# A change to a kernel

A Trainium2 kernel in Tile. Each change is traced through the code before it is run; then its result is given, and at the end why.

## The inputs

From the reference program:

~~~python
D_MODEL = 1024
BATCH = 1
SEQ = 256
DEPTH = 2
CHUNK = 64
N_A_LAYERS = DEPTH // 2
N_B_LAYERS = DEPTH - N_A_LAYERS
A_HEADS = 8
A_KEY_DIM = 128
A_VAL_DIM = D_MODEL // A_HEADS
A_FORGET_DIM = A_HEADS * A_KEY_DIM
A_IN_DIM = 2 * A_FORGET_DIM + 2 * D_MODEL
B_HEADS = 16
B_HEAD_DIM = D_MODEL // B_HEADS
B_DIM = B_HEADS * B_HEAD_DIM
B_PAST_CHUNKS = 8
B_BAND = (B_PAST_CHUNKS + 1) * CHUNK
REL_CLIP = 256
N_REL = REL_CLIP + CHUNK
FFN_DIM = -(-8 * D_MODEL // (3 * 256)) * 256
NORM_EPS = 1e-6
N_MOD = 6
MASK_VALUE = -1e30
MIN_FORGET = 1e-30
DEPTH_2 = 1
N_MIXERS = 4
N_HEADS = 16
GROUP_HEADS = N_HEADS // N_MIXERS
HEAD_DIM = D_MODEL // N_HEADS
GROUP_WIDTH = GROUP_HEADS * HEAD_DIM
MOBA_BLOCK = 256
MOBA_TOPK = 3
NSA_KV_HEADS = 1
NSA_CMP_LEN = 32
NSA_CMP_STRIDE = 16
NSA_CMP_HIDDEN = 2 * HEAD_DIM
NSA_SEL_BLOCK = 64
NSA_SEL_TOPN = 16
NSA_WINDOW = 512
DIFF_QK_DIM = HEAD_DIM // 2
SWA_KV_HEADS = 2
SWA_WINDOW = 128
D_FF = 4 * D_MODEL
CONV_WIDTH = 3
Q_BLOCK = 128
def setup_inputs(seed=0):
    out = dict(first_inputs(seed))
    for name, value in second_inputs(seed + 1).items():
        if name != "x":
            out[name + "_2"] = value
    return out
def setup_inputs(seed=0):
    import zlib
    import numpy as np
    out = dict(_drawn_inputs(seed))
    spreads = {}
    factors = {'norm_mix': 6.692,
     'norm_ffn': 4.598,
     'a_out_norm': 8.0,
     'kv_norm': 8.0,
     'kv_mod_b': 3.176,
     'attn_post_norm_2': 3.529,
     'ffn_pre_norm_2': 3.439,
     'ffn_post_norm_2': 52.672,
     'nsa_cmp_pos_k_2': 54.129,
     'nsa_cmp_b1_k_2': 200.0,
     'nsa_cmp_b1_v_2': 50.388,
     'diff_lambda_q1_2': 6.335,
     'diff_lambda_k1_2': 3.244,
     'diff_lambda_q2_2': 6.954,
     'diff_lambda_k2_2': 4.731,
     'diff_subln_2': 4.637,
     'swa_sinks_2': 117.296,
     'ffn_conv_b_2': 24.36,
     'nsa_cmp_w1_k_2': 3.253,
     'nsa_cmp_w2_k_2': 3.364,
     'nsa_cmp_pos_v_2': 6.331}
    for name, (base, spread) in spreads.items():
        noise = np.random.default_rng([zlib.crc32(name.encode()), seed]).standard_normal(out[name].shape)
        drawn = base * np.exp(spread * noise) if base else spread * noise
        out[name] = jnp.asarray(drawn.astype(out[name].dtype))
    for name, factor in factors.items():
        out[name] = (out[name] * factor).astype(out[name].dtype)
    return out
~~~

## The kernel

This version passes the check below. Parts that the changes do not touch are left out, as marked.

~~~python
import math
from contextlib import ExitStack
import numpy as np
import concourse.bass as bass
import concourse.tile as tile
from concourse import mybir
from concourse._compat import with_exitstack
F32 = mybir.dt.float32
F32R = mybir.dt.float32r
I32 = mybir.dt.int32
AF = mybir.ActivationFunctionType
OP = mybir.AluOpType
AX = mybir.AxisListType
P = 128
D = 1024
KT = 8
S = 256
# ... lines 18 to 20 left out
MASKED = -1e30
LEVELS = (64, 32, 16, 8, 4, 2, 1)
# ... lines 23 to 26 left out
RAW_BUFS = 7
WT_BUFS = 4
AHEAD = 2
UNIT = 1088
B2_ORDER = """
u50 sca u60 u51 u52 nq0 u53 ab:0 cx nq1 h0 h1 sc:0 col ex:0 u61 h2 h3 dq0 c0 fi:0 sc:1 c1 dq1 ex:1 c2 ab:2
fi:1 c3 dk0 tr:0 sc:2 ex:2 c4 dk1 sc:3 fi:2 c5 dv0 ab:4 tr:1 pv:0 dv1 pv:1 c6 ex:3 sq0 sc:4 tr:2 ne0 fi:3 ab:5
sq1 ex:4 sk0 ey:4 tr:3 ab:6 sc:5 fi:4 sk1 pv:2 pv:3 mi:4 ab:7 ex:5 mq0 ey:5 tr:4 fi:5 r0 sc:6 mq1 ex:6 fi:6
mi:5 sc:7 pv:4 mk0 mk1 ab:8 tr:5 ne1 no:4 ex:7 mv0 fi:7 pv:5 sc:8 tr:6 mv1 tr:7 no:5 r1 ab:9 ex:8 fi:8 P0 pv:6
sc:9 r3 P1 pv:7 tr:8 P2 ex:9 fi:9 P3 pv:8 tr:9 P4 P5 pv:9 r2 P6
"""
L1_ORDER = """
u0 v0 v1 y20 u1 u2 y21 u3 y22 v2 u4 ka0 u5 kb0 u6 u7 q2 u8 u9 ka1 qa0 y30 kb1 qb0 qa1 sc0 qb1 sc1 y31 y32 z2
ex0 ex1 ka2 fi0 sc2 v3 fi1 tr0 y33 y34 sc3 ex2 kb2 tr1 y35 fi2 y36 qa2 qb2 pv0 qa3 sc4 y37 qb3 sc5 ka3 ex4 q3
y40 y41 ex3 v4 pv1 y42 fi3 kb3 v5 ex5 tr2 sc6 fi4 tr3 pv2 fi5 ex6 sc7 tr4 y43 pv3 fi6 ex7 y44 fi7 v6 y45 v7
# ... lines 42 to 55 stand in the diff
    t = np.arange(P)[None, :]
    ident = np.eye(P, dtype=np.float32)
# ... lines 58 to 72 stand in the diff
        pair.append((si // (2 * h) == ti // (2 * h)) & (si % (2 * h) < h) & (ti % (2 * h) >= h))
    pair.append(si == ti)
    pair = np.concatenate(pair, 1).astype(np.int32)
    q = np.arange(P)[:, None]
    k = np.arange(S)[None, :]
    dist0 = q - k[:, :P]
    dist1 = q + P - k
    dist = np.concatenate([dist0, dist1], 1).astype(np.float32)
    causal = np.where(dist >= 0, dist, -MASKED).astype(np.float32)
    window = np.where((dist >= 0) & (dist < 128), dist, -MASKED).astype(np.float32)
    slopes = _slopes(1)
    end = np.arange(15) * 16 + 31
    tok = np.arange(2)[None, :, None] * P + np.arange(P)[:, None, None]
    ok = (end[None, None, :] <= tok)
    cb = np.zeros((P, 2, 2, 2, 15), np.float32)
    for e in range(2):
        for p in range(2):
            b = (-slopes[2 * p + e] * (tok - end).astype(np.float32)).astype(np.float32)
            cb[:, e, p] = np.where(ok, b, MASKED)
# ... lines 92 to 98 stand in the diff
class Unit:
    def __init__(self, k, w, pieces, raw=False):
        self.k, self.w, self.pieces, self.raw_only = k, w, pieces, raw
        self.raw = self.hi = self.lo = None
class Step:
    def __init__(self, fn, units=(), cost=1.0):
        self.fn, self.units, self.cost, self.before = fn, list(units), cost, None
def weave(main, side, start=0.0, end=1.0):
    if not side:
        return list(main)
# ... lines 109 to 118 left out
    out.extend(side[j:])
    return out
@with_exitstack
def kernel_body(ctx: ExitStack, tc: tile.TileContext, x, c, mod_w, mod_b, norm_mix, norm_ffn,
                      ffn_w_in, ffn_w_out, a_w_in, a_w_out, a_lb, a_out_norm, kv_norm, kv_mod_w,
                      kv_mod_b, kv_w, b_w_q, b_w_o, b_rel_bias, final_norm, attn_pre_norm_2,
                      attn_post_norm_2, ffn_pre_norm_2, ffn_post_norm_2, w_in_2, w_out_2,
                      nsa_cmp_pos_k_2, nsa_cmp_w1_k_2, nsa_cmp_b1_k_2, nsa_cmp_w2_k_2,
# ... lines 127 to 133 stand in the diff
    big = ctx.enter_context(tc.tile_pool(name="big", bufs=1))
    wts = ctx.enter_context(tc.tile_pool(name="wts", bufs=1))
    wk = ctx.enter_context(tc.tile_pool(name="wk", bufs=2))
    phase = {}
    ps = ctx.enter_context(tc.tile_pool(name="ps", bufs=1, space=bass.MemoryType.PSUM))
    ctx.enter_context(tc.manual_schedule())
    def slot(i, dt=F32, w=2048):
        return big.tile([P, w], dt, name=f"s{i}", tag=f"s{i}", bufs=1)
    def bank(tag="b", bufs=3):
        return ps.tile([P, 512], F32, name="pb_" + tag, tag=tag, bufs=bufs)
    def acc_bank():
        return bank("acc", 4)
# ... lines 146 to 150 left out
    def ph(w, name, bufs=2, dt=F32, tag=None):
        return phase["p"].tile([P, w], dt, name=name, tag=tag or name, bufs=bufs)
    def small(w, name, bufs=2, dt=F32):
        return wk.tile([P, w], dt, name=name, tag=name, bufs=bufs)
# ... lines 155 to 157 left out
    state = {"pos": 0, "dma": 0, "conv": 0, "conv_w": 0, "used_w": 0, "look": -1, "late": None}
    consumed = []
    def emit_dma(u):
        u.raw = wts.tile([P, UNIT], F32, name="w_raw", tag="w_raw", bufs=RAW_BUFS)[:, :u.k * u.w]
        u.raw = u.raw.rearrange("p (k w) -> p k w", k=u.k)
        for c0, w, ap, *pr in u.pieces:
            p0, p1 = pr or (0, P)
            SY.dma_start(u.raw[p0:p1, :, c0:c0 + w], ap)
    def emit_conv(u):
        n = u.k * u.w
        hi = wts.tile([P, UNIT], F32R, name="w_hi", tag="w_hi", bufs=WT_BUFS)[:, :n]
        lo = wts.tile([P, UNIT], F32R, name="w_lo", tag="w_lo", bufs=WT_BUFS)[:, :n]
        raw = u.raw.rearrange("p k w -> p (k w)")
        SC.copy(hi, raw)
        if state["late"] is None:
            DV.tensor_sub(lo, raw, hi.bitcast(F32))
        else:
            state["late"].append((lo, raw, hi.bitcast(F32)))
        u.hi = hi.rearrange("p (k w) -> p k w", k=u.k)
        u.lo = lo.rearrange("p (k w) -> p k w", k=u.k)
# ... lines 178 to 199 left out
    def run(steps):
        for st in steps:
# ... lines 202 to 204 left out
        for st in steps:
# ... lines 206 to 213 left out
            for i, u in enumerate(st.units):
# ... lines 215 to 218 left out
    def unit_A(w, r0, c0, k=4, width=256):
        ap = w[r0:r0 + k * P, c0:c0 + width].rearrange("(k p) m -> p k m", p=P)
        return Unit(k, width, [(0, width, ap)])
    def unit_row(w, r0):
        ap = w[r0:r0 + P, :].rearrange("(k p) m -> p k m", p=P)
        return Unit(1, D, [(0, D, ap)])
    def unit_gemv(w, r0, c0):
        ap = w[r0:r0 + P, c0:c0 + D].rearrange("(k p) m -> p k m", p=P)
        return Unit(1, D, [(0, D, ap)], raw=True)
    def mm3(o, whi, wlo, xhi, xlo, start, stop):
        PE.matmul(o, lhsT=whi, rhs=xhi, start=start, stop=False, skip_group_check=True)
        PE.matmul(o, lhsT=whi, rhs=xlo, start=False, stop=False, skip_group_check=True)
        PE.matmul(o, lhsT=wlo, rhs=xhi, start=False, stop=stop, skip_group_check=True)
    def lin_A(w, c0, act, evac, alloc=bank):
        box = {}
        def half(i, u):
            if i == 0:
                box["p"] = alloc()
            p = box["p"]
            xhi, xlo = act()
            for k in range(4):
                for m in range(2):
                    mm3(p[:, 256 * m:256 * m + 256], u.hi[:, k, P * m:P * m + P], u.lo[:, k, P * m:P * m + P],
                        xhi[:, 4 * i + k], xlo[:, 4 * i + k], i == 0 and k == 0 and m == 0, i == 1 and k == 3)
            if i == 1:
                evac(p)
        return [Step(lambda u: half(0, u), [unit_A(w, 0, c0)], 2.6),
                Step(lambda u: half(1, u), [unit_A(w, 512, c0)], 2.6)]
    def lin_B(w, c0, act, evac):
        box = {}
        def quarter(i, u):
            if i == 0:
                box["p"] = [acc_bank(), acc_bank()]
# ... lines 252 to 264 left out
    def out_proj(w, ks, operand, evac, nlast=2):
        box = {}
        def first(i, u):
            if i == 0:
                box["a"] = [acc_bank() for _ in range(4)]
            hi, lo = operand(ks[i])
            acc_pairs(box["a"], u, hi, lo, range(4), i == 0, False)
        n0 = len(ks) - nlast
        def last(*us):
            for j in range(4):
                for i, u in enumerate(us, n0):
                    hi, lo = operand(ks[i])
                    acc_pairs(box["a"], u, hi, lo, [j], False, i == len(ks) - 1)
                evac(j, box["a"][j])
        st = [Step(lambda u, i=i: first(i, u), [unit_row(w, P * ks[i])], 2.6) for i in range(n0)]
        st.append(Step(last, [unit_row(w, P * k) for k in ks[n0:]], 2.6 * nlast))
        return st
    early = cst.tile([P, 256], F32, name="early")
    ident, mean_d = early[:, 0:128], early[:, 128:256]
# ... lines 284 to 328 left out
    def vcol(n):
        o, r, _ = VB[n]
# ... lines 331 to 361 left out
        GP.dma_start(sinks_b, bass.AP(tensor=swa_sinks_2.tensor, offset=swa_sinks_2.offset, ap=[[0, P], [1, 4]]))
# ... lines 363 to 366 left out
        DV.tensor_scalar(ca, ca, 1.0, None, op0=OP.add)
# ... lines 368 to 370 left out
    def square(src, w=512):
        sq = small(512, "sq", 3)
        SC.activation(sq[:, :w], src, AF.Square)
        return sq
    def x_sum(b):
        sq = small(512, "sq", 3)
# ... lines 377 to 381 left out
        SC.activation(m, m, AF.Ln, bias=epsc, scale=1.0 / D)
        SC.activation(m, m, AF.Exp, scale=-0.5)
# ... lines 384 to 400 left out
    def stat_mm(st, sq, j, n=4):
# ... lines 402 to 404 left out
    def rstd_of(st, w=256, name="rstd", bufs=2):
        r = small(512, name, bufs)[:, :w]
        SC.activation(r, st, AF.Ln, bias=epsc, scale=1.0)
        SC.activation(r, r, AF.Exp, scale=-0.5)
# ... lines 409 to 428 left out
        DV.tensor_scalar(sinks_8, sinks_b, 8.0, None, op0=OP.mult)
# ... lines 430 to 436 left out
    def gemv(w, c0, dst, bias, on_pe=KT, tags=("ga", "ga")):
# ... lines 438 to 463 left out
        st = [Step(lambda u, k=k: acc(k, u), [unit_gemv(w, P * k, c0)], 0.5) for k in range(KT)]
# ... lines 465 to 468 left out
    def gemv_w(*a):
# ... lines 470 to 472 left out
    def gemv_mod(layer, i, gemv=gemv):
        return gemv(mod_w[layer], D * i, modT[layer][:, 8 * i:8 * i + 8], modb[layer][:, 8 * i:8 * i + 8])
    def mod(layer, i):
        return modT[layer][:, 8 * i:8 * i + 8]
    def a_col(dst, gain, sc):
        DV.scalar_tensor_tensor(dst, sc, 1.0, gain, op0=OP.add, op1=OP.mult)
    ubox = {}
    def apply(*args):
        for _ in apply_parts(*args):
            pass
    def apply_parts(tag, slots, A, B, rstd, lag=0, k0=0, k1=KT):
        if k0 == 0:
            hi = slot(slots[0], F32R).rearrange("p (k t) -> p k t", k=KT)
            lo = slot(slots[1], F32R).rearrange("p (k t) -> p k t", k=KT)
            ubox[tag] = (hi, lo)
        hi, lo = ubox[tag]
        ts = {}
        for i in range(k0, k1 + 1 + lag):
            if i < k1:
                t = small(256, "nt", 3)
                ts[i] = t
                DV.scalar_tensor_tensor(t, hT()[:, i], A[:, i:i + 1], rstd, op0=OP.mult, op1=OP.mult)
            k = i - lag
            if k0 <= k < k1:
                if B is None:
                    SC.copy(hi[:, k], ts[k])
                else:
                    SC.activation(hi[:, k], ts[k], AF.Identity, bias=B[:, k:k + 1], scale=1.0)
# ... lines 501 to 508 left out
    def act(tag):
        return lambda: ubox[tag]
# ... lines 511 to 514 left out
    def barrier(stat, first, then, fill):
# ... lines 516 to 520 left out
        return fill[:NB] + [Step(f)] + fill[NB:]
# ... lines 522 to 531 left out
    def residual(gate, stat, tables=False):
        def evac(j, p):
            for m in range(2):
                k = 2 * j + m
                DV.scalar_tensor_tensor(hT()[:, k], p[:, 256 * m:256 * m + 256], gate()[:, k:k + 1], hT()[:, k],
                                        op0=OP.mult, op1=OP.add)
            sq = square(hT()[:, 2 * j:2 * j + 2].rearrange("p k t -> p (k t)"))
# ... lines 539 to 542 left out
            stat[j] = sq
# ... lines 544 to 546 left out
    st0 = {}
# ... lines 548 to 550 left out
    def gemv_tile(k, i):
        c0 = P * (2 * i + k % 2)
        def acc(u):
            if i and k % 2 == 0:
                gbox["g"] = bank("gv", 1)
            for n in range(KT):
                j = n % 4
                PE.matmul(gbox["g"][32 * j:32 * j + 32, c0:c0 + P], lhsT=crep[:, n, :], rhs=u.raw[:, n, :],
                          start=n < 4, stop=n >= 4, tile_position=(0, 32 * j))
        ap = mod_w[0][:, D * i + P * k:D * i + P * k + P].rearrange("(k p) m -> p k m", p=P)
        return Step(acc, [Unit(KT, P, [(0, P, ap)], raw=True)], 0.6)
    def gemv_copy(i0=0, i1=2):
        if i1 == 2:
            gbox["s"] = small(512, "sig", 2)
        SC.copy(gbox["s"][:, 256 * i0:256 * i1], gbox["g"][:, 256 * i0:256 * i1])
    def gemv_sum(h, i0=0, i1=2):
        p = bank("gv", 1) if i1 - i0 == 2 else bank()
        for n in range(2 * i0, 2 * i1):
            PE.transpose(p[:, P * n:P * n + P], gbox["s"][:, P * n:P * n + P], ident)
        r = small(4, "gsum", 2)
        DV.tensor_reduce(r[:, 2 * i0:2 * i1], p.rearrange("p (n j r) -> p n j r", n=4, j=4)[:, 2 * i0:2 * i1, :, 0],
                         axis=AX.X, op=OP.add)
# ... lines 573 to 577 left out
    def u0_part(h, look):
        for i, _ in enumerate(apply_parts("u0", (1, 2), cols[:, 0:8], mod(0, 0), st0["r"], 0, 2 * h, 2 * h + 2)):
            if i == 0 and state["late"]:
                DV.tensor_sub(*state["late"].pop())
                state["late"] = None
        state["look"] = look
    xp = [Step(lambda j=j: x_prep(j)) for j in range(4)] + [Step(x_stat)]
    xs = [Step(lambda b=b: x_sum(b)) for b in range(2)]
    gq = [[gemv_tile(2 * h + e, i) for i in (1, 0) for e in range(2)] + [Step(gemv_copy), Step(lambda h=h: gemv_sum(h))]
          for h in range(4)]
    def first_conv():
        state["look"], state["late"] = 0, []
    steps += [Step(start_c)] + xs + xp[:2] + gq[0][:2] + [Step(vec_prep)]
    steps += [Step(lambda: gemv_copy(1, 2)), Step(lambda: gemv_sum(0, 1, 2))] + gq[0][2:3] + xp[4:]
    steps += gq[0][3:4] + [Step(lambda: gemv_copy(0, 1)), Step(lambda: gemv_sum(0, 0, 1))] + [Step(first_conv)]
    tab = {}
    LATE = 3 * P + 2 * 384 + 120 + 30 + 15
    late = cst.tile([P, LATE], F32, name="late")
    mean_h, mean_64 = late[:, 0:128], late[:, 128:256]
    causal, window = late[:, 256:640], late[:, 640:1024]
    cmp_bias, cmp_ok, flip = late[:, 1024:1144], late[:, 1144:1174], late[:, 1174:1302]
    pick15 = late[:, 1302:1317]
    one_lb, lb = cols[:, 8:16], cols[:, 16:24]
    def start_u():
# ... lines 602 to 612 stand in the diff
        z = small(KT, "lbz", 1)
        DV.tensor_sub(z, a, a)
        SC.activation(z, z, AF.Exp)
        r = small(KT, "lbr", 1)
        DV.reciprocal(r, z)
        DV.tensor_mul(z, z, r)
# ... lines 619 to 626 stand in the diff
        T["q"] = slot(3).rearrange("p (k t) -> p k t", k=KT)
        T["sg"] = slot(5).rearrange("p (k t) -> p k t", k=KT)
        T["k"] = slot(4).rearrange("p (k t) -> p k t", k=KT)
        T["f"] = slot(7).rearrange("p (k t) -> p k t", k=KT)
        v = slot(6)
        T["v"] = [v[:, 0:D], v[:, D:2 * D]]
    steps.append(Step(start_hgrn))
    qf, qf_evac, g_steps = [], [], []
    for j in range(4):
        def ev_q(p, j=j):
            SC.activation(T["q"][:, 2 * j:2 * j + 2].rearrange("p k t -> p (k t)"), p, AF.Silu)
        qf_evac.append(ev_q)
    def gates_of(sg, j):
        for m in range(2):
            h = 2 * j + m
            s_ = sg[:, 256 * m:256 * m + 256]
            DV.tensor_scalar(T["f"][:, h], s_, one_lb[:, h:h + 1], lb[:, h:h + 1], op0=OP.mult, op1=OP.add)
            DV.tensor_scalar(T["k"][:, h], s_, cols[:, 24 + h:25 + h], one_lb[:, h:h + 1], op0=OP.mult, op1=OP.add)
    def pair(n, j):
        return T[n][:, 2 * j:2 * j + 2].rearrange("p k t -> p (k t)")
    def sig_a(t):
        DV.tensor_scalar(t, t, 2.0 ** 60, None, op0=OP.min)
    def sig_b(t):
        SC.activation(t, t, AF.Ln, bias=ones[:, 0:1], scale=1.0)
        SC.activation(t, t, AF.Exp, scale=-1.0)
    for j in range(2):
        def ev_f(p, j=j):
            sg = small(512, "sig", 2)
            SC.activation(sg, p, AF.Sigmoid)
            gates_of(sg, j)
        qf_evac.append(ev_f)
    items = {}
# ... lines 659 to 665 stand in the diff
    for j in range(4):
        def ev_g(p, j=j):
# ... lines 668 to 674 stand in the diff
    G = {}
    first = {}
    def lin_first(h, a, u):
        xhi, xlo = ubox["u0"]
        if h == 0 and a == 0:
            for n in range(2):
                first[n] = acc_bank()
            for w, x_, k in ((u.hi, xhi, 0), (u.hi, xhi, 1), (u.hi, xlo, 0), (u.hi, xlo, 1), (u.lo, xhi, 0), (u.lo, xhi, 1)):
                for n in range(2):
                    for m in range(2):
                        c0 = 256 * n + P * m
                        PE.matmul(first[n][:, 256 * m:256 * m + 256], lhsT=w[:, k, c0:c0 + P], rhs=x_[:, k],
                                  start=m == 0 and k == 0 and w is u.hi and x_ is xhi, stop=False, skip_group_check=True)
            return
        for n in (2 * a, 2 * a + 1):
            if h == 0:
                first[n] = acc_bank() if n < 4 else bank()
            for k in range(2):
                for m in range(2):
                    c0 = 256 * (n % 2) + P * m
                    mm3(first[n][:, 256 * m:256 * m + 256], u.hi[:, k, c0:c0 + P], u.lo[:, k, c0:c0 + P],
# ... lines 696 to 698 left out
    lf = [[Step(lambda u, h=h, a=a: lin_first(h, a, u), [unit_A(wa, 256 * h, (0, 512, 1024)[a], 2, 512)], 2.6)
           for a in range(3)] for h in range(4)]
    for h in range(4):
        steps += [Step(lambda h=h: u0_part(h, LOOK if h == 3 else 1))] + [Step(start_w)] * (h == 3) + lf[h][:1]
        if h < 3:
            if h == 0:
                steps += xp[2:4]
            steps += gq[h + 1][:5] + lf[h][1:2] + gq[h + 1][5:] + lf[h][2:]
            if h == 2:
                steps += [Step(start_t)]
        else:
            steps += lf[h][1:]
    v_steps = []
    for j in range(2):
        def ev_v(pp, j=j):
# ... lines 714 to 772 stand in the diff
            else:
                AB[p] = AB[p - 2]
# ... lines 775 to 825 stand in the diff
            PE.matmul(b[:, 256 * h:256 * h + P], lhsT=vs[0], rhs=AB[p][:, 256 * h:256 * h + P], start=True, stop=True)
            PE.matmul(b[:, 256 * h + P:256 * h + 256], lhsT=vs[0], rhs=A1[p][:, P * h:P * h + P], start=h == 0,
                      stop=False, skip_group_check=True)
            PE.matmul(b[:, 256 * h + P:256 * h + 256], lhsT=vs[1], rhs=AB[p][:, 256 * h + P:256 * h + 256],
                      start=False, stop=True, skip_group_check=True)
    def hg_sq(p):
        OP_[p, "sq"] = square(OP_[p])
    def hg_st(p):
        st = acc_bank() if p < 3 else bank()
        PE.matmul(st, lhsT=mean_h, rhs=OP_[p, "sq"], start=True, stop=True)
        OP_[p, "st"] = st
    def hg_r(p):
        OP_[p, "r"] = rstd_of(OP_[p, "st"], 512)
    def hg_n(p):
        o = T["f"][:, 2 * p:2 * p + 2].rearrange("p k t -> p (k t)")
# ... lines 841 to 852 stand in the diff
        lo, o, hi = OP_[p, "o"]
        DV.tensor_sub(lo, o, hi.bitcast(F32))
    def ordered(items, order, name):
        order = order.split()
        assert sorted(order) == sorted(items), set(order) ^ set(items)
        return [s for key in order for s in items[key]]
    def S_(f, *a, cost=1.0):
# ... lines 860 to 886 stand in the diff
            items[f"q{i}"] = g[8:-1]
# ... lines 888 to 894 stand in the diff
        def first():
            if layer == 0:
                open_phase("mid")
                A_["flip"] = ph(P, "flip", 1, F32R)
                DV.tensor_copy(A_["flip"], flip)
            a_col(A, nffn[layer], mod(layer, 4))
        return first, lambda: apply(tag, slots, A, mod(layer, 3), stat["r"])
    def ffn(w_gate, c_gate, w_up, c_up, w_out, rounds, u, gated, hidden, down, down_last, mid=None):
        HB = {}
        gu = []
        for r in range(rounds):
# ... lines 906 to 909 left out
            gate, up = lin_A(w_gate, c_gate + 256 * r, u, ev_gate), lin_A(w_up, c_up + 256 * r, u, ev_up)
            if mid:
                up[0].before = lambda r=r: mid(HB[r])
            gu.append(gate + up)
        box = {}
        def dn(r, i, un):
            if r == 0 and i == 0:
                box["a"] = [acc_bank() for _ in range(4)]
# ... lines 918 to 921 left out
        st = list(gu[0])
        for r in range(1, rounds):
            st += gu[r]
            for i in range(2):
                st.append(Step(lambda un, r=r, i=i: dn(r - 1, i, un), [unit_row(w_out, 256 * (r - 1) + P * i)], 2.6))
        st.append(Step(dn_last, [unit_row(w_out, 256 * (rounds - 1) + P * i) for i in range(2)], 5.2))
        return st
    def split_hidden(r, hid):
        h = slot(5 + 2 * (r % 2), F32R)
        hi, lo = h[:, 0:512], h[:, 512:D]
        SC.copy(hi, hid)
        DV.tensor_sub(lo, hid, hi.bitcast(F32))
        return (hi.rearrange("p (m t) -> p m t", m=2), lo.rearrange("p (m t) -> p m t", m=2))
    def swi_gate(r, g):
        sg = small(512, "sig", 2)
# ... lines 937 to 960 left out
    def bias_turn(i, u):
        if i == 0:
            A_["bias"] = ph(4096, "bias", 1).rearrange("p (h c) -> p h c", h=16)
            GP.memset(A_["bias"][0:64, :, 192:256], MASKED)
        n = P if i < 3 else 64
        for s in range(2):
# ... lines 967 to 970 left out
            c0 = 64 * i + 32 * s
            SC.copy(A_["bias"][P - n:P, :, c0:c0 + 32], b[P - n:P].rearrange("p (c h) -> p h c", h=16))
    bias_steps = [Step(lambda u, i=i: bias_turn(i, u), [unit_bias(i)], 0.6) for i in range(4)]
# ... lines 974 to 977 left out
    steps += weave(f0, late_fin(kv_gemv + [gemv_mod(1, 0, gemv_v), gemv_mod(1, 1, gemv_v), bias_steps]), 0.04, 0.96)
    g12 = gemv_mod(1, 2, gemv_x)
# ... lines 980 to 983 left out
    def kv_start():
        apply("kv", (1, 2), cols[:, 40:48], kvmodT[:, 0:8], stB["r"])
        v = slot(6)
# ... lines 987 to 992 left out
    u1 = [Step(lambda i=i: u1_part(i), [], 0.1) for i in range(10)]
    kv_v = []
    for j in range(2):
        def ev_v1(pp, j=j):
            for b in range(2):
                SC.copy(A_["v"][b][:, 512 * j:512 * j + 512], pp[b])
        kv_v += lin_B(kv_w, D + 512 * j, act("kv"), ev_v1)
    qk_steps = []
    for j in range(4):
        def ev_k(p, j=j):
            A_["k", j] = ph(512, "lk", 2)
            SC.copy(A_["k", j], p)
        def ev_q1(p, j=j):
            A_["q", j] = ph(512, "lq", 2)
            SC.activation(A_["q", j], p, AF.Copy, scale=0.125)
        qk_steps.append(lin_A(kv_w, 256 * j, act("kv"), ev_k) + lin_A(b_w_q[0], 256 * j, act("u1"), ev_q1))
    def at_scores(qs, ks, alloc=acc_bank):
        bs = [alloc() for _ in qs]
        for i, (q_, k_) in enumerate(zip(qs, ks)):
            PE.matmul(bs[i][:, 0:P], lhsT=q_[:, 0:P], rhs=k_[:, 0:P], start=True, stop=True)
        for i, (q_, k_) in enumerate(zip(qs, ks)):
            PE.matmul(bs[i][:, P:384], lhsT=q_[:, P:S], rhs=k_, start=True, stop=True)
        return bs
    def add_max(t, mx, i, bs, b0, b1, init=-3e38):
        for blk, (cs, bias) in enumerate(((slice(0, P), b0), (slice(P, 384), b1))):
            DV.tensor_tensor_reduce(t[:, i, cs], bs[i][:, cs], bias, op0=OP.add, op1=OP.max, scale=1.0, scalar=init,
                                    accum_out=mx[:, 2 * blk + i:2 * blk + i + 1])
    def softmax_max(mx, scale, sinks=None):
# ... lines 1021 to 1058 left out
    def pv(o, pt, v0, v1, start, stop):
        PE.matmul(o, lhsT=v0, rhs=pt[:, 0:S], start=start, stop=False, skip_group_check=True)
# ... lines 1061 to 1095 left out
    items = {}
# ... lines 1097 to 1124 left out
    def final_residual(j, p):
# ... lines 1126 to 1131 left out
        hi, lo = ubox["b2"]
# ... lines 1133 to 1141 left out
        sq = square(hT()[:, 2 * j:2 * j + 2].rearrange("p k t -> p (k t)"))
        sf = ph(768, "att", 4)[:, 0:512]
        for k in ks:
            SC.activation(sf[:, 256 * (k % 2):256 * (k % 2) + 256], hT()[:, k], AF.Square,
                          scale=vcol("final_norm")[:, k:k + 1])
# ... lines 1147 to 1162 left out
    def b2_scale():
        stat_lag(4, [stD, stE])
        open_phase("b2")
        r1 = rstd_of(stD["p"][:, 0:256])
# ... lines 1167 to 1169 left out
        r2 = rstd_of(t)
# ... lines 1171 to 1248 left out
    def ev_u6(p):
# ... lines 1250 to 1252 left out
        gv = g.rearrange("p (b w) -> p b w", b=2)
        SC.activation(gv, B_["v6"][:, :, 128:140], AF.Exp, scale=-1.0)
        DV.tensor_scalar(g, g, 1.0, None, op0=OP.add)
# ... lines 1256 to 1273 left out
    def add_alibi(bs, key, scale, sinks=None, sinks8=None):
# ... lines 1275 to 1297 left out
    def m_pv(p):
        o = bank()
        for e in range(2):
            c0 = 64 * (2 * p + e)
# ... lines 1302 to 1319 left out
        DV.tensor_scalar(rb, rb, neg_lam, None, op0=OP.mult)
# ... lines 1321 to 1329 left out
    def d_pv(p):
        o = bank("gv", 1) if p else acc_bank()
        for e in range(2):
            c0 = 64 * (2 * p + e)
# ... lines 1334 to 1338 left out
        st = bank()
# ... lines 1340 to 1354 left out
    def c_hid(j, u):
        for l in range(8):
            g = l % 4
            for e in range(2):
                PE.matmul(B_["hid"][e][32 * g:32 * g + 32, 0:P], lhsT=B_["xp"][64 * e:64 * e + 64, 8 * j + l, :],
                          rhs=u.raw[64 * e:64 * e + 64, l, :], start=j == 0 and l < 4, stop=j == 3 and l >= 4,
                          tile_position=(64 * e, 32 * g), skip_group_check=True)
# ... lines 1362 to 1383 left out
        DV.tensor_scalar(z, z, 0.044715, 1.0, op0=OP.mult, op1=OP.add)
# ... lines 1385 to 1390 left out
        DV.tensor_scalar(z, z, 1.0, None, op0=OP.add)
# ... lines 1392 to 1416 left out
        DV.tensor_reduce(m8, s8, axis=AX.X, op=OP.max)
# ... lines 1418 to 1422 left out
        DV.tensor_reduce(r8, s8, axis=AX.X, op=OP.add)
# ... lines 1424 to 1447 left out
    def n_fin(it):
# ... lines 1449 to 1451 left out
        r2 = r.rearrange("p (b i) -> p b i", b=2)
# ... lines 1453 to 1455 left out
    def n_pv(it):
# ... lines 1457 to 1460 left out
        c0 = 0 if j == 1 else 64
# ... lines 1462 to 1478 left out
    def s_pv(p):
        o = bank("gv", 1)
        for e in range(2):
            c0 = 140 + 64 * p
# ... lines 1483 to 1494 left out
    def f2_evac(j, p):
        B_["y", j] = p
        sq = square(p)
# ... lines 1498 to 1503 left out
    def f2_start():
        st = bank()
# ... lines 1506 to 1508 left out
        hi = slot(1, F32R).rearrange("p (k t) -> p k t", k=KT)
        lo = slot(2, F32R).rearrange("p (k t) -> p k t", k=KT)
        ubox["f2"] = (hi, lo)
        pre = vcol("ffn_pre")
        for k in range(KT + 2):
            if k < KT:
                t = small(256, "nt", 3)
                DV.scalar_tensor_tensor(t, B_["y", k // 2][:, 256 * (k % 2):256 * (k % 2) + 256],
                                        vcol("attn_post")[:, k:k + 1], r, op0=OP.mult, op1=OP.mult)
                GP.tensor_add(hT()[:, k], hT()[:, k], t)
                SC.activation(hi[:, k], hT()[:, k], AF.Identity, scale=pre[:, k:k + 1])
            if k > 1:
                DV.scalar_tensor_tensor(lo[:, k - 2], hT()[:, k - 2], pre[:, k - 2:k - 1],
                                        hi[:, k - 2].bitcast(F32), op0=OP.mult, op1=OP.subtract)
        for j in range(4):
            stF[j] = ph(768, "att", 4)[:, 0:512]
            SC.activation(stF[j], hT()[:, 2 * j:2 * j + 2].rearrange("p k t -> p (k t)"), AF.Square)
    def f2_scale():
        st = bank()
# ... lines 1528 to 1530 left out
    def rs_pair():
        return B_["rs"][:, None, :].to_broadcast([P, 2, S])
    def conv_gate(r, g):
        if r == 0:
            f2_scale()
        a = ph(768, "att", 4)[:, 0:512]
        DV.tensor_mul(a.rearrange("p (m t) -> p m t", m=2), g.rearrange("p (m t) -> p m t", m=2), rs_pair())
        z = small(512, "sig", 2)
        for m in range(2):
            f = 2 * r + m
            am, zm = a[:, 256 * m:256 * m + 256], z[:, 256 * m:256 * m + 256]
            SC.activation(zm, am, AF.Identity, bias=vcol("conv_b")[:, f:f + 1], scale=vc_t[:, 64 + f:65 + f])
            DV.scalar_tensor_tensor(zm[:, 1:256], am[:, 0:255], vc_t[:, 32 + f:33 + f], zm[:, 1:256], op0=OP.mult,
                                    op1=OP.add)
            DV.scalar_tensor_tensor(zm[:, 2:256], am[:, 0:254], vc_t[:, f:f + 1], zm[:, 2:256], op0=OP.mult,
                                    op1=OP.add)
        return z
    def conv_gelu(z):
        SC.activation(z, z, AF.Gelu_apprx_tanh)
        zp = z.rearrange("p (m t) -> p m t", m=2)
        GP.tensor_mul(zp, zp, rs_pair())
    def down_B(acc, un, hi, lo, start, tbs=(0, 1), stop=False):
# ... lines 1553 to 1556 left out
    def down_B_last(acc, us, h):
        exp_tables()
        grow = [B_["grow"][:, 512 * i:512 * i + 512] for i in range(2)]
        for b in range(2):
            a = acc[2 * b:2 * b + 2]
            ss, o = small(4, "ss", 2), [ph(512, "ot", 4) for _ in range(2)]
            for i in range(2):
# ... lines 1564 to 1566 left out
                sq = small(512, "sq", 3)
                SC.activation(sq, a[i], AF.Square, accum_out=ss[:, i:i + 1])
                if i == 0:
                    DV.tensor_mul(o[0], a[0], grow[0])
            m = small(1, "ms", 2)
            DV.tensor_add(m, ss[:, 0:1], ss[:, 1:2])
            DV.tensor_mul(o[1], a[1], grow[1])
            SC.activation(m, m, AF.Ln, bias=epsc, scale=1.0 / D)
            SC.activation(m, m, AF.Exp, scale=-0.5)
            for i in range(2):
                DV.scalar_tensor_tensor(o[i], o[i], m, B_["xtok"][b][:, 512 * i:512 * i + 512], op0=OP.mult, op1=OP.add)
                SY.dma_start(out[0, P * b:P * b + P, 512 * i:512 * i + 512], o[i])
    def x_tok_step(b, j):
        if j == 0:
            B_.setdefault("xtok", []).append(slot(3 + b)[:, 0:D])
        p = bank("gv", 1)
        for i in range(4):
            PE.transpose(p[:, P * i:P * i + P], hT()[:, 4 * j + i, P * b:P * b + P], ident)
        SC.copy(B_["xtok"][b][:, 512 * j:512 * j + 512], p)
    def grow_load():
        B_["grow"] = ph(D, "grow", 1)
        GP.dma_start(B_["grow"], bass.AP(tensor=ffn_post_norm_2.tensor, offset=ffn_post_norm_2.offset,
# ... lines 1589 to 1591 left out
    fs = {"sc": {"m": m_sc, "d": d_sc, "n": n_sc, "s": s_sc}, "ex": {"m": m_ex, "d": d_ex, "n": n_ex, "s": s_ex},
          "fi": {"m": lambda p: ms_fin("m", p), "d": d_fin, "n": n_fin, "s": lambda p: ms_fin("s", p)},
          "pv": {"m": m_pv, "d": d_pv, "n": n_pv, "s": s_pv}, "ey": {"d": d_ex2}, "mi": {"d": d_mix},
          "no": {"d": d_norm}}
    items = {"sca": [Step(b2_scale)], "col": [Step(b2_cols)], "cx": [S_(c_x)]}
    for key, st in (("u5", p_u5), ("nq", p_nq), ("u6", p_u6), ("dq", p_dq), ("dk", p_dk), ("dv", p_dv), ("sq", p_sq),
                    ("sk", p_sk), ("mq", p_mq), ("mk", p_mk), ("mv", p_mv), ("P", proj[:7])):
        for n, s in enumerate(st):
            items[f"{key}{n}"] = [s]
    for i, it in enumerate(mixers):
# ... lines 1602 to 1606 left out
        if kind != "n" or p[1] == 2:
            items[f"ab:{i}"] = [S_(ab_step, it)]
    for n in range(4):
        items[f"h{n}"] = [Step(lambda u, n=n: c_hid(n, u), [unit_w1(n)], 0.6)]
        items[f"r{n}"] = [S_(b2_res, n)]
    for n, f in enumerate((c_copy, c_sum, c_act, c_act2, c_kv, c_sc, c_tr)):
# ... lines 1613 to 1615 left out
    steps += [Step(b2_start)] + ordered(items, B2_ORDER, "b2") + proj[7:]
    steps.append(Step(f2_start))
    f2 = ffn(ffn_w_gate_2[0], 0, ffn_w_up_2[0], 0, ffn_w_down_2[0], 16, act("f2"), conv_gate, mul_hidden, down_B, down_B_last, conv_gelu)
    steps += weave(f2, [S_(grow_load)] + [S_(x_tok_step, b, j) for b in range(2) for j in range(2)], 0.1, 0.7)
# ... lines 1620 to 1623 left out
_INS = ["x", "c", "mod_w", "mod_b", "norm_mix", "norm_ffn", "ffn_w_in", "ffn_w_out", "a_w_in", "a_w_out",
        "a_lb", "a_out_norm", "kv_norm", "kv_mod_w", "kv_mod_b", "kv_w", "b_w_q", "b_w_o", "b_rel_bias",
        "final_norm", "attn_pre_norm_2", "attn_post_norm_2", "ffn_pre_norm_2", "ffn_post_norm_2", "w_in_2",
        "w_out_2", "nsa_cmp_pos_k_2", "nsa_cmp_w1_k_2", "nsa_cmp_b1_k_2", "nsa_cmp_w2_k_2",
        "nsa_cmp_pos_v_2", "nsa_cmp_w1_v_2", "nsa_cmp_b1_v_2", "nsa_cmp_w2_v_2", "diff_lambda_q1_2",
        "diff_lambda_k1_2", "diff_lambda_q2_2", "diff_lambda_k2_2", "diff_subln_2", "swa_sinks_2",
        "ffn_w_gate_2", "ffn_w_up_2", "ffn_conv_w_2", "ffn_conv_b_2", "ffn_w_down_2"]
def kernel(**inputs):
    import concourse.bacc as _bacc
    from concourse.bass_utils import run_bass_kernel_spmd
# ... lines 1634 to 1640 stand in the diff
        aps.append(nc.dram_tensor(name, a.shape, mybir.dt.from_np(a.dtype), kind="ExternalInput").ap())
    out = nc.dram_tensor("out_0_dram", (1, S, D), F32, kind="ExternalOutput").ap()
    with tile.TileContext(nc) as tc:
        kernel_body(tc, *aps, out)
    r = run_bass_kernel_spmd(nc, [arrays], core_ids=[0])
    return r.results[0]["out_0_dram"]
~~~

## The check

Each version is built for the chip and then run in the instruction-level simulator with its race detector on. The run must end, and the outputs must be finite and agree with the reference within bounds. A version can fail by a data race, a semaphore race, a deadlock, NaN or inf, wrong values, a read of memory that it has not written, or a refusal by the build. The simulator fills memory that was never written with NaN and refuses most reads of bytes that still belong to an earlier tile. Tile gives a tile its slot at its first write; tiles of one tag take their slots in the order in which the code first writes them, while other ready work may be reordered; a deadlock over slots is found when the kernel is built. The race detector takes semaphore waits and drains, with what follows from them, as order. Queue order serves between TensorE's matmuls and transposes, except in the row-tile case below; on another engine it does not order a compute instruction's write after an earlier compute instruction's read, whatever the distance. It also counts as data races, when nothing orders them, two engines on one PSUM bank and 32-partition quadrant, reads included; two matmuls from different row tiles of one tiling mode into one bank and quadrant; and two Pool instructions in which different Q7 cores both read or both write the same 16 partitions, the cores being counted from each operand's start partition. A wait on an engine's compute instruction covers its earlier compute instructions. Most reads of SBUF or PSUM bytes last written under another tensor's name are refused, padding included.

## Change 1, to the kernel above

~~~diff
--- before.py
+++ after.py
@@ -42,14 +42,12 @@
 tr5 o0 y46 y47 pv4 tr6 o1 o2 z3 q4 pv5 pv6 tr7 o3 pv7 z4 o4 o5
 """
 HG_ORDER = """
-la0 v0 lb0 lc0 v1 v2 h t0 tl0 v3 v4 e05 v5 e04 e02 e07 v6 e00 y20 v7 e06 la1 e03 e01 lb1 x07 x00 x06 f2 x04
-s00 lc1 x03 t1 m00 x05 x02 x01 c00 fa2 m01 m02 c01 s01 tl1 e17 c02 s02 y21 e11 e12 y22 e10 pv0 e13 fb2 sq0 e14
-y23 fc2 w0 y30 x12 q2 st0 e16 f3 e15 wa0 wb0 fa3 la2 x16 x10 wc0 x14 fb3 lb2 r0 y31 x13 x11 n0 w1 x15 x17 s10
-m10 y32 c10 s11 lc2 y40 y33 m12 wa1 s12 m11 fc3 w2 c11 la3 wa2 wb1 t2 c12 tl2 wc1 w3 e23 e27 e25 e24 y41 wa3
-pv1 e26 sq1 e22 x27 e20 x26 e21 lb3 st1 x20 z3 r1 s20 wb2 lc3 x22 m22 t3 x21 n1 x25 o0 x23 tl3 x24 m21 y42 m20
-c21 s22 z2 s21 o1 e36 e37 c20 e31 c22 ol0 e32 e33 pv2 y43 e30 e35 x30 q4 ol1 sq2 x32 x31 wc2 e34 x33 s30 st2
-r2 n2 x37 x34 x35 s32 a0 x36 wb3 a1 wc3 m30 s31 c30 m31 c31 m32 c32 z4 a2 pv3 o2 sq3 a3 st3 r3 ol2 n3 a4 o3 a5
-ol3
+d0 d1 s08 f20 s07 u06 s18 f21 s17 u16 s06 u05 c00 y20 f30 fa2 s16 u15 c10 s05 u04 f31 fb2 s15 u14 s04 u03 c01
+y21 v0 fc2 fa3 s14 u13 c11 s03 u02 d2 v1 fb3 s13 u12 s02 u01 c02 y22 v2 fc3 s12 u11 c12 s01 u00 d3 v3 s11 u10
+s00 y23 v4 pv0 sq0 s10 s28 q2 v5 s27 u26 st0 z2 v6 r0 s38 s26 u25 c20 y30 v7 s37 u36 s25 u24 w00 s36 u35 c30 s24
+u23 c21 w01 wa0 s35 u34 s23 u22 y31 w10 wb0 pv1 sq1 s34 u33 c31 s22 u21 c22 w11 wc0 wa1 n0 st1 s33 u32 s21 u20
+y32 w20 wb1 r1 o0 s32 u31 c32 s20 w21 wc1 n1 pv2 sq2 s31 u30 y33 ol0 w30 o1 wa2 s30 st2 z3 y40 w31 ol1 wb2 r2
+pv3 sq3 wc2 wa3 n2 y41 a0 st3 wb3 o2 y42 a1 wc3 r3 ol2 n3 y43 a2 o3 ol3 z4 a3 a4 a5
 """
 def _tables():
     s = np.arange(P)[:, None]
@@ -58,15 +56,6 @@
     mean_d = np.full((P, P), 1.0 / D, np.float32)
     mean_h = np.full((P, P), 1.0 / P, np.float32)
     mean_64 = np.where(s // 64 == t // 64, 1.0 / 64, 0.0).astype(np.float32)
-    def level(h):
-        r = (t // (2 * h)) * 2 * h + h - 1
-        up = t > r
-        return np.where(up, (s > r) & (s <= t), (s > t) & (s <= r)).astype(np.float32)
-    lv = {h: level(h) for h in LEVELS}
-    suf = (s > t).astype(np.float32)
-    pre = (s <= t).astype(np.float32)
-    span = [suf, lv[64], lv[32], lv[16], lv[8], lv[4], lv[2], lv[1], pre, lv[64], lv[32], lv[16]]
-    span = np.concatenate(span, 1)
     si, ti = s % 32, t[:, :32]
     pair = []
     for h in LEVELS[2:]:
@@ -92,7 +81,7 @@
     early = np.concatenate([ident, mean_d], 1)
     late = np.concatenate([mean_h, mean_64, causal, window, cb.reshape(P, -1),
                            ok.astype(np.float32).reshape(P, -1), ident[::-1], np.tile(np.eye(32, dtype=np.float32)[:, :15], (4, 1))], 1)
-    return early, span, pair, late
+    return early, pair, late
 def _slopes(mixer):
     sl = np.power(np.float32(2.0), np.arange(1, 17, dtype=np.float32) * np.float32(-8.0 / 16))
     return sl[mixer::4].astype(np.float32)
@@ -127,7 +116,7 @@
                       nsa_cmp_pos_v_2, nsa_cmp_w1_v_2, nsa_cmp_b1_v_2, nsa_cmp_w2_v_2,
                       diff_lambda_q1_2, diff_lambda_k1_2, diff_lambda_q2_2, diff_lambda_k2_2,
                       diff_subln_2, swa_sinks_2, ffn_w_gate_2, ffn_w_up_2, ffn_conv_w_2,
-                      ffn_conv_b_2, ffn_w_down_2, t_early, t_span, t_pair, t_late, out):
+                      ffn_conv_b_2, ffn_w_down_2, t_early, t_pair, t_late, out):
     nc = tc.nc
     PE, DV, SC, GP, SY = nc.tensor, nc.vector, nc.scalar, nc.gpsimd, nc.sync
     cst = ctx.enter_context(tc.tile_pool(name="cst", bufs=1))
@@ -602,11 +591,8 @@
         load_vectors()
     def start_t():
         open_phase("hg")
-        tab["m"] = ph(12 * P, "mtab", 1, F32R)
         tab["p"] = ph(6 * 32, "pairm", 1, I32)
         SY.dma_start(tab["p"], t_pair)
-        tab["raw"] = ph(4096, "x", 1)[:, 0:12 * P]
-        SY.dma_start(tab["raw"], t_span)
     def start_w():
         vec_prep2()
         a = vcol("a_lb")
@@ -619,8 +605,6 @@
         DV.tensor_sub(lb, z, z)
         DV.tensor_scalar(one_lb, lb, -1.0, 1.0, op0=OP.mult, op1=OP.add)
         DV.tensor_scalar(cols[:, 24:32], one_lb, -1.0, None, op0=OP.mult)
-    def hg_load():
-        DV.tensor_copy(tab["m"], tab["raw"])
     T = {}
     wa = a_w_in[0]
     def start_hgrn():
@@ -659,7 +643,8 @@
     for j in range(2, 4):
         def ev_f2(p, j=j):
             SC.activation(pair("k", j), p, AF.Exp, scale=-1.0)
-        items[f"f{j}"] = lin_A(wa, 1024 + 256 * j, act("u0"), ev_f2, acc_bank)
+        for n, st in enumerate(lin_A(wa, 1024 + 256 * j, act("u0"), ev_f2, acc_bank)):
+            items[f"f{j}{n}"] = [st]
         items[f"fa{j}"] = [Step(lambda j=j: sig_a(pair("k", j)))]
         items[f"fb{j}"] = [Step(lambda j=j: sig_b(pair("k", j)))]
         items[f"fc{j}"] = [Step(lambda j=j: gates_of(pair("k", j), j))]
@@ -668,7 +653,8 @@
             G[j] = small(512, "sq", 3)
             SC.activation(G[j], p, AF.Exp, scale=-1.0)
             DV.tensor_copy(pair("sg", j), p)
-        items[f"w{j}"] = lin_A(wa, 3072 + 256 * j, act("u0"), ev_g, acc_bank)
+        for n, st in enumerate(lin_A(wa, 3072 + 256 * j, act("u0"), ev_g, acc_bank)):
+            items[f"w{j}{n}"] = [st]
         items[f"wa{j}"] = [Step(lambda j=j: sig_a(G[j]))]
         items[f"wb{j}"] = [Step(lambda j=j: sig_b(G[j]))]
         items[f"wc{j}"] = [Step(lambda j=j: DV.tensor_mul(pair("sg", j), pair("sg", j), G[j]))]
@@ -714,59 +700,38 @@
             for b in range(2):
                 SC.copy(T["v"][b][:, 512 * j:512 * j + 512], pp[b])
         v_steps += lin_B(wa, 2048 + 512 * j, act("u0"), ev_v)
-    LF, X, AB, A1, CB, OP_ = {}, {}, {}, {}, {}, {}
-    def hg_la(p):
-        f, l2 = pair("f", p), small(512, "sig", 2)
-        DV.tensor_scalar(l2, f, 1e-30, 2.0 ** -60, op0=OP.max, op1=OP.min)
-        DV.tensor_scalar(f, f, 2.0 ** -60, None, op0=OP.max)
-        LF[p] = f, l2
-    def hg_lb(p):
-        f, l2 = LF[p]
-        SC.activation(l2, l2, AF.Ln, scale=2.0 ** 60)
-        SC.activation(f, f, AF.Ln)
-    def hg_lc(p):
-        f, l2 = LF[p]
-        DV.tensor_add(f, f, l2)
-        LF[p] = f
-    def hg_t(p):
-        b = bank()
-        for i in range(2):
-            for h in range(2):
-                PE.transpose(b[:, 256 * i + P * h:256 * i + P * h + P],
-                             LF[p][:, 256 * h + P * i:256 * h + P * i + P], ident)
-        hi = ph(512, "lfh", 2, F32R)
-        lo = ph(512, "lfl", 2, F32R)
-        SC.copy(hi, b)
-        LF[p] = (hi, lo, b)
-    def hg_tl(p):
-        hi, lo, b = LF[p]
-        DV.tensor_sub(lo, b, hi.bitcast(F32))
-    def hg_e(p, h, i, s):
-        if p not in X:
-            X[p] = ph(4096, "x", 1).rearrange("p (h l b t) -> p h l b t", h=2, l=8, b=2)
-        hi, lo, _ = LF[p]
-        b = bank()
-        c0 = 512 * s + (1024 if i == 1 and s == 0 else 0)
-        o = 256 * i + P * h
-        PE.matmul(b, lhsT=hi[:, o:o + P], rhs=tab["m"][:, c0:c0 + 512], start=True, stop=False)
-        PE.matmul(b, lhsT=lo[:, o:o + P], rhs=tab["m"][:, c0:c0 + 512], start=False, stop=True)
-        SC.activation(X[p][:, h, 4 * s:4 * s + 4, i, :], b.rearrange("p (l t) -> p l t", l=4), AF.Exp)
-    def hg_g(p, l):
-        q2 = T["q"][:, 2 * p:2 * p + 2]
-        k2 = T["k"][:, 2 * p:2 * p + 2]
+    AB, A1, CB, OP_ = {}, {}, {}, {}
+    DP, QP, SB = {}, {}, {}
+    def hg_d(p):
+        f = pair("f", p)
+        GP.tensor_scalar(f, f, 1e-30, 1.0, op0=OP.max, op1=OP.mult)
+        QP[p] = ph(512, "qp", 4)
+        GP.tensor_mul(QP[p], pair("q", p), f)
+        DP[p] = {1: f}
+        d, o = ph(504, "dp", 4), 0
+        for h in (2, 4, 8, 16, 32, 64):
+            two = DP[p][h // 2].rearrange("p (n s) -> p n s", s=2)
+            DP[p][h] = d[:, o:o + 512 // h]
+            GP.tensor_mul(DP[p][h], two[:, :, 0], two[:, :, 1])
+            o += 512 // h
+    def hg_u(p, l):
+        h = LEVELS[l]
+        d = DP[p][h]
+        k, q = pair("k", p), QP[p]
         if l == 0:
-            DV.tensor_mul(X[p][:, :, 0, 0, :], X[p][:, :, 0, 0, :], k2[:, :, 0:P])
-            DV.tensor_mul(X[p][:, :, 0, 1, :], X[p][:, :, 0, 1, :], q2[:, :, P:S])
+            d, k, q = (t.rearrange("p (h t) -> p h t", h=2) for t in (d, k, q))
+            GP.tensor_mul(k[:, :, 0:64], k[:, :, 0:64], d[:, :, 1:2].to_broadcast([P, 2, 64]))
+            DV.tensor_mul(q[:, :, 192:256], q[:, :, 192:256], d[:, :, 2:3].to_broadcast([P, 2, 64]))
             return
-        hs = LEVELS[l - 1]
-        e = X[p][:, :, l].rearrange("p h b t -> p h (b t)").rearrange("p h (n s t) -> p h n s t", s=2, t=hs)
-        kv = k2.rearrange("p h (n s t) -> p h n s t", s=2, t=hs)
-        qv = q2.rearrange("p h (n s t) -> p h n s t", s=2, t=hs)
-        DV.tensor_mul(e[:, :, :, 0, :], e[:, :, :, 0, :], kv[:, :, :, 0, :])
-        DV.tensor_mul(e[:, :, :, 1, :], e[:, :, :, 1, :], qv[:, :, :, 1, :])
-    def hg_s(p, ls):
-        b = acc_bank() if p < 3 else bank()
-        if ls == (0,):
+        n = 256 // h
+        d = d.rearrange("p (n s) -> p n s", s=2)
+        k, q = (t.rearrange("p (n s t) -> p n s t", s=2, t=h) for t in (k, q))
+        GP.tensor_mul(k[:, :, 0], k[:, :, 0], d[:, :, 1:2].to_broadcast([P, n, h]))
+        DV.tensor_mul(q[:, :, 1], q[:, :, 1], d[:, :, 0:1].to_broadcast([P, n, h]))
+    def hg_s(p, l):
+        k = pair("k", p)
+        q = pair("q", p) if l == 8 else QP[p]
+        if l == 8:
             if p < 2:
                 AB[p] = ph(512, f"ab{p}", 1)
                 GP.memset(AB[p], 0.0)
@@ -775,51 +740,50 @@
             A1[p] = ph(256, "a1", 2)
             CB[p] = ph(P, "cb", 2)
             GP.memset(CB[p], 0.0)
+        if l > 2:
+            if l % 2 == 0:
+                SB[p] = bank()
+            b = SB[p]
+            for a in range(4):
+                for j in range(0, P, 32):
+                    o = P * (l % 2) + 32 * a
+                    PE.matmul(b[j:j + 32, o:o + 32], lhsT=k[:, P * a + j:P * a + j + 32],
+                              rhs=q[:, P * a + j:P * a + j + 32], start=True, stop=True, tile_position=(0, j))
+            return
+        b = bank()
+        if l == 0:
             for h in range(2):
-                PE.matmul(b[:, P * h:P * h + P], lhsT=X[p][:, h, 0, 0, :], rhs=X[p][:, h, 0, 1, :], start=True,
-                          stop=True)
+                PE.matmul(b[:, P * h:P * h + P], lhsT=k[:, 256 * h:256 * h + P], rhs=q[:, 256 * h + P:256 * h + 256],
+                          start=True, stop=True)
             SC.copy(A1[p], b[:, 0:256])
             return
         ab = AB[p].rearrange("p (a t) -> p a t", a=4)
-        if ls == (1,):
+        if l == 1:
             for a in range(4):
-                g = X[p][:, a // 2, 1, a % 2, :]
-                PE.matmul(b[0:64, 64 * a:64 * a + 64], lhsT=g[:, 0:64], rhs=g[:, 64:P], start=True, stop=True)
+                PE.matmul(b[0:64, 64 * a:64 * a + 64], lhsT=k[:, P * a:P * a + 64], rhs=q[:, P * a + 64:P * a + P],
+                          start=True, stop=True)
             SC.copy(ab[0:64, :, 64:P], b[0:64, 0:256].rearrange("p (a t) -> p a t", a=4))
             return
-        if ls == (2,):
-            for a in range(4):
-                g = X[p][:, a // 2, 2, a % 2, :]
-                for j in (0, 64):
-                    PE.matmul(b[j:j + 32, 32 * a:32 * a + 32], lhsT=g[:, j:j + 32], rhs=g[:, j + 32:j + 64],
-                              start=True, stop=True, tile_position=(0, j))
+        for a in range(4):
             for j in (0, 64):
-                SC.copy(ab[j:j + 32, :, j + 32:j + 64], b[j:j + 32, 0:P].rearrange("p (a t) -> p a t", a=4))
-            return
-        for i, l in enumerate(ls):
-            for a in range(4):
-                h, blk = a // 2, a % 2
-                gl = gr = X[p][:, h, l, blk, :] if l < 8 else None
-                if l == 8:
-                    gl = T["k"][:, 2 * p + h, P * blk:P * blk + P]
-                    gr = T["q"][:, 2 * p + h, P * blk:P * blk + P]
-                for j in range(0, P, 32):
-                    PE.matmul(b[j:j + 32, P * i + 32 * a:P * i + 32 * a + 32], lhsT=gl[:, j:j + 32],
-                              rhs=gr[:, j:j + 32], start=True, stop=True, tile_position=(0, j))
-        LF[p, ls] = b
+                PE.matmul(b[j:j + 32, 32 * a:32 * a + 32], lhsT=k[:, P * a + j:P * a + j + 32],
+                          rhs=q[:, P * a + j + 32:P * a + j + 64], start=True, stop=True, tile_position=(0, j))
+        for j in (0, 64):
+            SC.copy(ab[j:j + 32, :, j + 32:j + 64], b[j:j + 32, 0:P].rearrange("p (a t) -> p a t", a=4))
     def hg_c(p, ls):
         ab = AB[p].rearrange("p (a t) -> p a t", a=4)
-        b = LF[p, ls]
-        for i, l in enumerate(ls):
+        b = SB[p]
+        for l in ls:
             m = tab["p"][:, 32 * (l - 3):32 * (l - 2)]
+            o = P * (l % 2)
             DV.copy_predicated(CB[p].rearrange("p (a t) -> p a t", a=4), m[:, None, :].to_broadcast([P, 4, 32]),
-                               b[:, P * i:P * i + P].rearrange("p (a t) -> p a t", a=4))
-        if ls[-1] == 8:
+                               b[:, o:o + P].rearrange("p (a t) -> p a t", a=4))
+        if ls[-1] == 3:
             for j in range(0, P, 32):
                 (DV.tensor_copy if j < 64 else SC.copy)(ab[j:j + 32, :, j:j + 32],
                                                        CB[p][j:j + 32].rearrange("p (a t) -> p a t", a=4))
     def hg_pv(p):
-        b = acc_bank() if p < 3 else bank("gv", 1)
+        b = acc_bank() if p < 3 else bank()
         OP_[p] = b
         for h in range(2):
             vs = [T["v"][i][:, P * (2 * p + h):P * (2 * p + h) + P] for i in range(2)]
@@ -841,12 +805,8 @@
         DV.scalar_tensor_tensor(o, OP_[p], vcol("a_out_norm"), OP_[p, "r"], op0=OP.mult, op1=OP.mult)
         DV.tensor_mul(o, o, T["sg"][:, 2 * p:2 * p + 2].rearrange("p k t -> p (k t)"))
     def hg_o(p):
-        if p == 0:
-            T["ohi"] = slot(1, F32R).rearrange("p (k t) -> p k t", k=KT)
-            T["olo"] = slot(2, F32R).rearrange("p (k t) -> p k t", k=KT)
         o = T["f"][:, 2 * p:2 * p + 2].rearrange("p k t -> p (k t)")
-        hi = T["ohi"][:, 2 * p:2 * p + 2].rearrange("p k t -> p (k t)")
-        lo = T["olo"][:, 2 * p:2 * p + 2].rearrange("p k t -> p (k t)")
+        hi, lo = ph(512, "ohi", 4, F32R), ph(512, "olo", 4, F32R)
         SC.copy(hi, o)
         OP_[p, "o"] = lo, o, hi
     def hg_ol(p):
@@ -860,27 +820,26 @@
         return Step(lambda: f(*a), [], cost)
     def item(key, f, *a):
         items[key] = [S_(f, *a)]
-    LS = ((3, 4), (5, 6), (7, 8))
+    LS = ((8, 7), (6, 5), (4, 3))
     for p in range(4):
-        for n, f in (("la", hg_la), ("lb", hg_lb), ("lc", hg_lc), ("t", hg_t), ("tl", hg_tl), ("pv", hg_pv),
-                     ("sq", hg_sq), ("st", hg_st), ("r", hg_r), ("n", hg_n), ("o", hg_o), ("ol", hg_ol)):
+        for n, f in (("d", hg_d), ("pv", hg_pv), ("sq", hg_sq), ("st", hg_st), ("r", hg_r), ("n", hg_n), ("o", hg_o),
+                     ("ol", hg_ol)):
             item(f"{n}{p}", f, p)
-        for n in range(8):
-            item(f"e{p}{n}", hg_e, p, n // 2 % 2, n % 2, n // 4)
-            item(f"x{p}{n}", hg_g, p, n)
+        for l in range(9):
+            item(f"s{p}{l}", hg_s, p, l)
+        for l in range(7):
+            item(f"u{p}{l}", hg_u, p, l)
         for n in range(3):
-            item(f"s{p}{n}", hg_s, p, (n,))
-            item(f"m{p}{n}", hg_s, p, LS[n])
             item(f"c{p}{n}", hg_c, p, LS[n])
     for n in range(8):
         items[f"v{n}"] = v_steps[n:n + 1]
     stA = {}
-    aproj = out_proj(a_w_out[0], list(range(KT)), lambda k: (T["ohi"][:, k], T["olo"][:, k]),
+    aproj = out_proj(a_w_out[0], list(range(KT)), lambda k: tuple(OP_[k // 2, "o"][i][:, S * (k % 2):S * (k % 2) + S] for i in (2, 0)),
                      residual(lambda: mod(0, 2), stA))
     for n in range(6):
         items[f"a{n}"] = aproj[n:n + 1]
     for i in (2, 3, 4):
-        g = gemv_mod(0, i, gemv_w if i in [2, 4] else gemv)
+        g = gemv_mod(0, i, gemv_w if i == 2 else gemv)
         for n in range(4):
             items[f"y{i}{n}"] = g[2 * n:2 * n + 2]
         if g[8:-1]:
@@ -888,7 +847,6 @@
         items[f"z{i}"] = g[-1:]
     g05 = gemv_mod(0, 5)
     steps += [Step(exp_tables), Step(lambda: SY.dma_start(late, t_late))]
-    items["h"] = [Step(hg_load)]
     steps += ordered(items, HG_ORDER, "hg") + g05[:8 - NF] + aproj[6:]
     def apply_ffn(tag, slots, layer, stat, off_col):
         A = cols[:, off_col:off_col + 8]
@@ -1634,7 +1592,7 @@
     nc = _bacc.Bacc("TRN2", target_bir_lowering=False, num_devices=1)
     arrays, aps = {}, []
     host = [(n, np.ascontiguousarray(inputs[n])) for n in _INS]
-    host += list(zip(("t_early", "t_span", "t_pair", "t_late"), _tables()))
+    host += list(zip(("t_early", "t_pair", "t_late"), _tables()))
     for n, a in host:
         name = f"in_{n}_dram"
         arrays[name] = np.ascontiguousarray(a)
~~~

### Trace

1. The hunks in order.
- `HG_ORDER` is rewritten with new keys d, u, s(p,l), f20.., w00.. and no la/lb/lc/t/e/x/m/h.
- `_tables`, the argument list, `start_t` and `host` lose `t_span`, `tab["m"]` and `tab["raw"]`; `hg_load` goes.
- `f2/f3` and `w` are split into two keyed halves each.
- `hg_la..hg_g` become `hg_d` and `hg_u`: new tags `qp` and `dp`, in-place products on `T["k"]` and `T["f"]`.
- `hg_s` takes one level and puts l>2 scores into `SB[p]`, tag `b`, bufs 3. `hg_c` reads `SB[p]`.
- `hg_pv` for p=3 moves from the `gv` bank to `bank()`.
- `hg_o` uses `ph` tiles `ohi` and `olo`, bufs 4; `aproj` reads them through `OP_`.
- `LS` becomes `((8, 7), (6, 5), (4, 3))`. Layer gemv 4 uses `gemv`, and the `h` item goes.

2. Removed tables. Every printed use of `tab["m"]`, `tab["raw"]` and `hg_load` goes with the definitions. `_tables` returns early, pair, late, and `host` zips three names in that order, matching the signature. Nothing is left dangling there.

3. `hg_d` sizes. Does `dp` with 504 columns hold all the products? h=2 takes 256 at offset 0, h=4 128 at 256, h=8 64 at 384, h=16 32 at 448, h=32 16 at 480, h=64 8 at 496, ending at 504. Exact. `DP[p][1]=f`, and each level multiplies neighbours `two[:, :, 0]` and `two[:, :, 1]` of the previous one. All operands are SBUF on GpSimd, so the Trainium skill's ban on GpSimd touching PSUM (PSUM page) is not met.

4. Decay arithmetic. Is the level order right? Score l=7 is h=1: k at an even token against `QP = q*f` at the odd one, decay f[t]; right. `u06` (h=1): the left k is multiplied by d of the right half, and the right q by d of the left, so k reaches its 2-block's end and q starts at its 2-block's start. That is what s06 (h=2) needs. A middle trip: `u03` (h=8) comes before s03 (h=16), and mask index l-3=0 is h=16. The last: `u00` multiplies k[0:64] by d[1] and q[192:256] by d[2], for s00 across the 128 boundary. s01 uses k[P*a : P*a+64] after u01 (h=32), also right. l=8 uses the undecayed q with the diagonal mask, index 5. The mathematics is sound if each score reaches its own mask.

5. Does `d2` come after its gates? The order has `fc2 ... d2` and `fc3 ... d3`, so `T["f"]` and `T["k"]` of those pairs are written before. For p=0, 1, `ev_f` writes them earlier. Closed.

6. Shared `AB`. `AB[p] = AB[p - 2]` for p=2, 3. First writes into it are s21/s22 and c22, after `pv0`; for p=3, s32, s31 and c32 come after `pv1`. `CB` with bufs 2: the s28 memset comes after c02, the s38 memset after c12. No slot cycle shows there.

7. `hg_s` for l>2, with the order run by hand. The lines are `if l % 2 == 0: SB[p] = bank()` and `b = SB[p]`, writing columns `P * (l % 2)` onward, 128 wide. For p=0 the order string reads `d0 d1 s08 f20 s07 u06 s18 f21 s17 u16 s06 u05 c00`.
- s08: SB[0] = bank A, columns 0:128 written.
- s07: bank A, columns 128:256 written.
- s18, s17: SB[1] = bank B, both halves.
- s06: l=6 is even, so SB[0] = bank C, a new tile; columns 0:128 written with h=2 scores.
- c00: `hg_c(0, (8, 7))`.

Which bank does c00 read? `b = SB[p]` is evaluated when the step runs, and `ordered` returns the steps in string order, so b is bank C, not A. The replaced code kept `LF[p, ls]`, one entry per level pair; `SB` is keyed by p alone.

8. Following c00 on bank C. For l=8, o=0: `copy_predicated` reads b[:, 0:128], the h=2 scores, under the diagonal mask: wrong values. For l=7, o=128: it reads b[:, 128:256] of bank C. Who writes those columns? Only s05, l=5 being odd. The order goes on `c00 y20 f30 fa2 s16 u15 c10 s05`, so s05 comes after c00. No other matmul names bank C's tile before then. The read therefore covers 128 columns on all partitions never written under this tile. Tag `b` has three slots and served many earlier banks (`gemv_sum`, `lin_first`), so the bytes belong to an earlier tile, or are NaN if never used.

9. Does the mask spare it? `b[:, o:o + P]` is the full data operand, and the predicate chooses what is stored, not which bytes the operand names. Could Tile order the read after s05? It tracks dependencies as traced: s05's write follows the read, so s05 is the one that waits. The fault holds on every schedule.

10. The same at other trips. c10 follows `s16`, so it reads SB[1]'s new l=6 bank, whose second half s15 writes later. c01 follows `s04`, and its l=5 half needs s03, later. c02 follows s03 and is right. Pairs 2 and 3: `s26 u25 c20` and `s36 u35 c30` repeat the fault.

11. Something earlier at build? `lo, o, hi = OP_[p, "o"]` indexed `(2, 0)` gives hi, lo, both F32R; legal. `hg` phase space: mtab 6144, x 16384, lfh and lfl 8192 leave; qp 8192, dp about 8192, ohi and olo 16384 arrive. That is about 2 KiB of growth, and the total cannot be formed from printed lines. Bank slots: A's accesses end at s07, so it frees without c00; no cycle appears on tag `b`. `run`'s left-out lines could not be checked.

12. Weighing. The certain fault on every schedule is c00 reading unwritten columns 128:256 of the new `SB[0]` bank, since s06 rebinds `SB[0]` first. Wrong scores would also follow, but the refused read is met first. The forecast is a read of memory not written under its tile, with a build refusal or slot deadlock less likely.

Verdict before the run: it reads memory that it has not written, or goes out of bounds (chance of passing: 3 in 100).

### Result

The version read memory that it had not written, or went out of bounds.

~~~text
RuntimeError: Attempt to read data for psum tensor pb_b_1037 (id: 27) accessed memory that's potentially conflicting with
  - pb_b_416 (line 132, id: 18)
~~~

## Trying a fix

Steps 7 and 8 found it: the read of pb_b_1037 fits c00 on the second half of the bank s06 opened, and pb_b_416 is likely that slot's earlier tile. `SB` needs one entry per level pair in `hg_s` and `hg_c`, which also mends step 10's trips.

~~~diff
--- before.py
+++ after.py
@@ -743,6 +743,6 @@
         if l > 2:
             if l % 2 == 0:
-                SB[p] = bank()
-            b = SB[p]
+                SB[p, (l + 1) // 2] = bank()
+            b = SB[p, (l + 1) // 2]
             for a in range(4):
                 for j in range(0, P, 32):
@@ -773,5 +773,5 @@
     def hg_c(p, ls):
         ab = AB[p].rearrange("p (a t) -> p a t", a=4)
-        b = SB[p]
+        b = SB[p, ls[0] // 2]
         for l in ls:
             m = tab["p"][:, 32 * (l - 3):32 * (l - 2)]
~~~

Levels 8 and 7 share key 4, 6 and 5 key 3, 4 and 3 key 2, so each `hg_c` reads both halves its own scores wrote. The new risk is tag `b`: banks now live until their c step. By the order string at most three are live, as at s06 and s26, which just fits if freed slots are reused in any order. Left-out gemv or residual code holding one more would deadlock; that seems less likely than a pass. Chance of passing: 83 in 100.

The patched version passed the check.

The run confirms the cause: with one entry per level pair the read is no longer refused. It also shows that the third live bank causes no slot deadlock, a risk whose forecast rested partly on left-out lines; the patched version was not run on a chip. The patch cures the fault and keeps the whole change. It gives up the early release of banks on tag `b`. Moving each c step in `HG_ORDER` ahead of its pair's next even s step is another place to mend. Neither hunk was tested alone.

## Why change 1 failed

The deciding rule, that most reads of bytes which still belong to an earlier tile are refused, comes from the check and the message. That c00 is the reader is likely, as no step is named. Before the change, `LF[p, ls] = b` kept one bank per level pair, so a later pair's scores could not replace it. A chip would be harmed too (not run): the code puts h=2 scores under the diagonal mask at l=8 and stale columns under the h=1 mask.

The trace in hindsight. Steps 7 and 8 decided it, and they hold. Step 1 is loose in one place, since `T["f"]` is only clamped in place (its multiplier is 1.0) and the in-place products fall on `T["k"]` and `QP`. Recounted for step 11: the tags leaving sum to 6144 + 16384 + 8192 = 30720 bytes, those arriving to 8192 + 8064 + 16384 = 32640, a growth of 1920. The patched version settles that step's open doubts, phase space and slot cycles, which had rested partly on left-out lines; it also supports the decay arithmetic of step 4. The trips of step 10 were the same fault, and the patch removes it there too.

To carry over. When a change splits a step that produced a bank for several levels and reorders the pieces, check that the dictionary key under which the bank is kept is not rebound in the order string before its reader runs.
